# A change to a kernel

A Trainium2 kernel in raw Bass. Each change is traced through the code before it is run; then its result is given, and at the end why.

## The inputs

From the reference program:

~~~python
D_MODEL = 1024
BATCH = 1
SEQ = 256
DEPTH = 2
N_MIXERS = 4
RMS_EPS = 1e-6
LN_EPS = 1e-5
NEG_INF = -1e30
BIG = 1e9
D_FF = -(-8 * D_MODEL // (3 * 256)) * 256
CONV_WIDTH = 31
NSA_HEAD_DIM = 64
NSA_HEADS = D_MODEL // NSA_HEAD_DIM
NSA_KV_GROUPS = 4
NSA_CMP_BLOCK = 32
NSA_CMP_STRIDE = 16
NSA_SLC_BLOCK = 64
NSA_TOP_N = 16
NSA_LOCAL_BLOCKS = 2
NSA_WINDOW = 512
NSA_Q_CHUNK = 32
NSA_PROJ = NSA_HEADS * NSA_HEAD_DIM + 6 * NSA_KV_GROUPS * NSA_HEAD_DIM + 3 * NSA_HEADS
ROPE_THETA = 500000.0
ROPE_DIMS = NSA_HEAD_DIM // 4
S5_GROUP = 16
S5_STATE = 64
S5_N_GROUPS = D_MODEL // S5_GROUP
POOL_WINDOWS = (2, 4, 8, 16)
POOL_GROUP = D_MODEL // len(POOL_WINDOWS)
N_A_LAYERS = DEPTH // 2
N_B_LAYERS = DEPTH - N_A_LAYERS
N_META = 16
EPS = 1e-6
NEG_INF_2 = -1e30
D_FF_2 = 2816
GLA_HEADS = 4
GLA_DK = D_MODEL // 2 // GLA_HEADS
GLA_DV = D_MODEL // GLA_HEADS
GLA_QK = GLA_HEADS * GLA_DK
GLA_V = GLA_HEADS * GLA_DV
GLA_RANK = 16
GLA_TAU = 16.0
CHUNK = 64
N_Q_HEADS = 16
def setup_inputs(seed=0):
    out = dict(first_inputs(seed))
    for name, value in second_inputs(seed + 1).items():
        if name != "x":
            out[name + "_2"] = value
    return out
def setup_inputs(seed=0):
    import zlib
    import numpy as np
    out = dict(_drawn_inputs(seed))
    spreads = {}
    factors = {'nsa_q_gain': 8.0,
     'nsa_k_gain': 8.0,
     'nsa_cmp_pos': 6.304,
     'nsa_cmp_b1': 5.514,
     'gla_norm_2': 14.813,
     'kv_norm_2': 14.544,
     'swa_sinks_2': 48.154}
    for name, (base, spread) in spreads.items():
        noise = np.random.default_rng([zlib.crc32(name.encode()), seed]).standard_normal(out[name].shape)
        drawn = base * np.exp(spread * noise) if base else spread * noise
        out[name] = __import__('jax').numpy.asarray(drawn.astype(out[name].dtype))
    for name, factor in factors.items():
        out[name] = (out[name] * factor).astype(out[name].dtype)
    return out
~~~

## The kernel

This version passes the check below. Parts that the changes do not touch are left out, as marked.

~~~python
from contextlib import ExitStack
import numpy as np_
import concourse.bass as bass
from concourse import mybir
ALU = mybir.AluOpType
ACT = mybir.ActivationFunctionType
AX = mybir.AxisListType
F32 = mybir.dt.float32
F32R = mybir.dt.float32r
I32 = mybir.dt.int32
P = 128
D = 1024
KD = D // P
SEQ = 256
META = 16
L = SEQ + META
FF = 2816
KF = FF // P
# ... lines 19 to 25 stand in the diff
DH = 64
TWO_PI = (6.28125, 0.0019350051879882812, 3.019915981956752e-07)
PI_BELOW = 3.1415925
HALF_PI = 1.5707963267948966
NCMP = (SEQ - 32) // 16 + 1
FFN_A, FFN_B = 2 * KF, KD * KF_PARTS
STAGES = [("conv_in", 16), ("conv_out", 8), ("ffn0_a", FFN_A), ("ffn0_b", FFN_B),
          ("nsa_kv", 12), ("nsa_gate", 1), ("nsa_q", 8), ("nsa_out", 8), ("ffn1_a", FFN_A), ("ffn1_b", FFN_B),
          ("ffn2_a", FFN_A), ("ffn2_b", FFN_B),
          ("gla_lr", 1), ("gla_k", 4), ("gla_q", 4), ("gla_v", 8), ("gla_r", 8), ("gla_out", 8),
          ("ffn3_a", FFN_A), ("ffn3_b", FFN_B), ("kv", 4),
          ("ffn4_a", FFN_A), ("ffn4_b", FFN_B), ("swa_q", 8), ("swa_out", 8),
          ("ffn5_a", FFN_A), ("ffn5_b", FFN_B)]
BASE, TILE, SIZE = {}, {}, {}
HALVES = TILES = 0
for _name, _n in STAGES:
    BASE[_name], TILE[_name], SIZE[_name] = HALVES, TILES, _n
    HALVES += _n
    TILES += _n // KF_PARTS if _name.endswith("_b") else _n
PARAMS = [("mix0", 8), ("ffn0", 8), ("mix1", 8), ("ffn1", 8),
          ("conv_ba", 8), ("conv_bg", 8), ("conv_w", 8 * CONV), ("conv_b", 8), ("ln_g", 8), ("ln_b", 8),
          ("q_gain", 1), ("k_gain", 3), ("cmp_b1", 2), ("cmp_pos", 64),
          ("g2", 96), ("kv_norm", 8), ("gate_b", 4), ("gla_norm", 2), ("sinks", 16),
          ("inv_freq", 1), ("rope_sign", 1)]
COL = {}
_c = 0
for _name, _n in PARAMS:
# ... lines 53 to 58 left out
def last(name):
# ... lines 60 to 82 left out
def build(nc, a, out, upto):
    with ExitStack() as ctx:
        def sb(name, shape, dt=F32):
            return ctx.enter_context(nc.sbuf_tensor(name, shape, dt))
        def sem(name):
            return ctx.enter_context(nc.semaphore(name))
        x = sb("x", [P, KD, L])
        xh, xl = sb("xh", [P, KD, L], F32R), sb("xl", [P, KD, L], F32R)
# ... lines 91 to 98 left out
        ones, ones4 = sb("ones", [P, P]), sb("ones4", [P, P])
        eps = sb("eps", [P, 5])
        scr = sb("scr", [P, SCRATCH])
        acc = [ctx.enter_context(nc.psum_tensor(f"acc{i}", [P, 512], F32)) for i in range(4)]
        stat = ctx.enter_context(nc.psum_tensor("stat", [P, 512], F32))
        mix = [ctx.enter_context(nc.psum_tensor(f"mix{i}", [P, 512], F32)) for i in range(3)]
        const_ok = sem("const_ok")
        in_x, in_par = sem("in_x"), sem("in_par")
        raw_in = [sem(f"raw_in{i}") for i in range(RING)]
        w_hi, w_lo, used, acc_used = sem("w_hi"), sem("w_lo"), sem("used"), sem("acc_used")
        x_new = [sem("x_even"), sem("x_odd")]
        x_hi, x_lo = sem("x_hi"), sem("x_lo")
        sq_new, sum_ok, mean_ok, root_ok, rms_ok = (sem(n) for n in ("sq_new", "sum_ok", "mean_ok", "root_ok", "rms_ok"))
        y_new, t_new = sem("y_new"), sem("t_new")
        f_g, f_s, f_h, f_hi, f_lo = (sem(n) for n in ("f_g", "f_s", "f_h", "f_hi", "f_lo"))
        m_hi, m_lo = sem("m_hi"), sem("m_lo")
        out_ok = sem("out_ok")
        dve_step, act_step, pool_step = sem("dve_step"), sem("act_step"), sem("pool_step")
        def col(name, k=0):
            c = (COL[name] if isinstance(name, str) else name) + k
            return par[:, c:c + 1]
        def c0(u):
            return 0 if 4 <= u <= 7 else META
        def cg(u):
            return max(c0(u), c0(u + 1))
        def norm_of(u, post=False):
            return u if u < 5 else 5 + 2 * (u - 5) + (not post)
# ... lines 126 to 132 stand in the diff
            return v in [norm_of(u, True) for u in (5, 7, 8, 10)]
        mixers = {}
        cu = scr[:, 0:KD * (SEQ + CONV - 1)].rearrange("p (k t) -> p k t", k=KD)
        _o = KD * (SEQ + CONV - 1)
        cv = scr[:, _o:_o + KD * SEQ].rearrange("p (k t) -> p k t", k=KD)
        _o += KD * SEQ
        cw = scr[:, _o:_o + 4 * SEQ].rearrange("p (b k t) -> p b k t", b=2, k=2)
        _o = 8200
        cdiag = scr[:, _o:_o + 2 * PE_TAPS * P].rearrange("p (b n c) -> p b n c", b=2, n=PE_TAPS)
        c_u, c_diag, c_pe = sem("c_u"), sem("c_diag"), sem("c_pe")
        c_g, c_s, c_v, c_mu, c_d, c_sq, c_var, c_root, c_z, c_w, c_pad, c_tap = (
            sem(n) for n in ("c_g", "c_s", "c_v", "c_mu", "c_d", "c_sq", "c_var", "c_root", "c_z", "c_w", "c_pad", "c_tap"))
        def conv_pool(pool, step):
            pool.memset(cu[:, :, 0:CONV - 1], 0.0).then_inc(c_pad, 1)
        def conv_pe(pe, gemm, begin, opening):
            begin(0, ("conv_in", 0), ("conv_in", 1))
            for j in range(KD + 2):
                if 0 < j < KD:
                    gemm("conv_in", xh, xl, META, None, first=2 * j, last=2 * j + 2)
                if 0 < j <= KD:
                    pe.wait_ge(c_u, j)
                    pe.wait_ge(c_diag, j)
                    if j >= 3:
                        pe.wait_ge(c_v, j - 2)
                    for n in range(PE_TAPS):
                        s = CONV - PE_TAPS + n
                        ins = nc.tensor.matmul(mix[1 + j % 2][:, 0:SEQ], cdiag[:, j % 2, n, :], cu[:, j - 1, s:s + SEQ],
                                               start=(n == 0), stop=(n == PE_TAPS - 1))
# ... lines 161 to 170 left out
            gemm("conv_out", hh, hl, META, None, first=2)
        def conv_act(act, step, ahead, residual):
            def diagonals(j):
                if j >= 2:
                    act.wait_ge(c_pe, j - 1)
                for n in range(PE_TAPS):
                    ins = nc.scalar.activation(cdiag[:, (j + 1) % 2, n, :], ident[:], ACT.Copy,
                                               scale=col("conv_w", CONV * j + CONV - PE_TAPS + n))
# ... lines 179 to 205 left out
        def conv_dve(dve, step, ahead, tail):
# ... lines 207 to 210 left out
            def summed(j):
                dve.wait_ge(c_tap, (j + 1) * (CONV - PE_TAPS))
# ... lines 213 to 216 left out
            for j in range(KD):
# ... lines 218 to 224 left out
                dve.sem_inc(acc_used, 2)
# ... lines 226 to 231 left out
                for n in range(CONV - PE_TAPS):
# ... lines 233 to 289 left out
        def tables_dve(dve, step):
# ... lines 291 to 295 left out
            step(nc.vector.tensor_scalar(tint.bitcast(I32), tang, float(np_.float32(1 / (2 * np_.pi))), None, ALU.mult))
# ... lines 297 to 347 left out
        n_w, n_a, n_v, n_gate, n_sig, n_sq, n_mean, n_root, n_rec, n_perm, n_bc, n_used = (
            sem("n_" + s) for s in ("w", "a", "v", "gate", "sig", "sq", "mean", "root", "rec", "perm", "bc", "used"))
# ... lines 350 to 387 left out
        def nsa_pool_late(pool, step):
            pool.wait_ge(used, last("ffn0_b"))
# ... lines 390 to 404 left out
        def nsa_pe(pe, gemm, begin, opening):
# ... lines 406 to 427 left out
            for t in range(2, 12):
                gemm("nsa_kv", xh, xl, META, None, first=t, last=t + 1)
# ... lines 430 to 435 left out
            gemm("nsa_gate", xh, xl, META, None)
            for m in range(KD):
                gemm("nsa_q", xh, xl, META, None, first=m, last=m + 1)
# ... lines 439 to 443 left out
            pe.wait_ge(acc_used, TILE["nsa_q"] + 8)
# ... lines 445 to 448 left out
            for h in range(2):
                for c in range(2):
                    src = (nk, nv)[c]
                    for l in range(16):
                        ins = nc.tensor.matmul(acc[h][:, 32 * c:32 * c + 32], nw1[DH * h:DH * h + DH, c, l].rearrange("p s e -> p (s e)"),
                                               src[DH * h:DH * h + DH, 0:2, l:SEQ:16], start=(l == 0), stop=(l == 15))
                ins.then_inc(n_hid, 1)
            for c in range(2):
                ins = nc.tensor.matmul(acc[2][0:DH, c:c + 1], npb[0:DH, DH * c:DH * c + DH], nunit[0:DH, :], start=True, stop=True)
# ... lines 458 to 460 left out
            for h in range(2):
                pe.wait_ge(n_ev, 2 * h + 2)
                nc.tensor.matmul(acc[h][0:DH, 64:64 + 4 * NCMP], nfold, nev[:, h, :], start=True, stop=True).then_inc(n_fold, 1)
# ... lines 464 to 472 left out
            for b in range(2):
                for kt in range(2):
                    for t in range(2):
                        ins = nc.tensor.transpose((stat, acc[3])[b][:, 256 * kt + P * t:256 * kt + P * t + P],
# ... lines 477 to 479 left out
            for h in range(2):
                for t in range(2):
                    nc.tensor.matmul(acc[2][DH * h:DH * h + DH, 16 * t:16 * t + 16], nw2[0:DH, 0, :], nhk[0:DH, 2 * t + h, :],
# ... lines 483 to 488 left out
            for qt in range(2):
                for j in range(KD):
                    c = 256 * qt + 32 * j
                    ins = nc.tensor.matmul(acc[0][:, c:c + 32], nq[:, j, P * qt:P * qt + P], nkc[:, j // 4].rearrange("p h n -> p (h n)"),
                                           start=True, stop=True)
            ins.then_inc(n_cs, 1)
            def scores(n):
# ... lines 496 to 500 left out
                for qt in range(2):
                    ins = nc.tensor.matmul(acc[(n + 1) % 3][:, P * qt:P * qt + P * (qt + 1)], nq[DH * h:DH * h + DH, j, P * qt:P * qt + P],
                                           nk[DH * h:DH * h + DH, 2 + 2 * b + j // 4, 0:P * (qt + 1)], start=True, stop=True)
                ins.then_inc(n_s, 1)
            def turned(n):
# ... lines 506 to 510 left out
                dst = (acc[3], stat)[n % 2]
# ... lines 512 to 553 left out
            gemm("nsa_out", hh, hl, META, (m_lo, 8))
        def nsa_act(act, step, ahead, residual):
# ... lines 556 to 579 left out
            for h in range(2):
                act.wait_ge(n_hid, h + 1)
                nc.scalar.activation(nev[0:DH, h, :].rearrange("p (a n) -> p a n", a=4),
                                     acc[h][0:DH, 0:64].rearrange("p (a n) -> p a n", a=4)[:, :, 0:NCMP], ACT.Copy).then_inc(n_ev, 1)
                nc.scalar.activation(nev[DH:P, h, :].rearrange("p (a n) -> p a n", a=4),
                                     acc[h][DH:P, 0:64].rearrange("p (a n) -> p a n", a=4)[:, :, 1:NCMP + 1], ACT.Copy).then_inc(n_ev, 1)
# ... lines 586 to 588 left out
            for h in range(2):
                nc.scalar.activation(nhk[0:DH, h:4:2, 0:NCMP], acc[h][0:DH, 64:64 + 2 * NCMP].rearrange("p (t n) -> p t n", t=2),
                                     ACT.Gelu_apprx_tanh, bias=nbias[0:DH, 0:1]).then_inc(n_gelu, 1)
                for t in range(2):
                    src = acc[h][0:DH, 64 + NCMP * (2 + t):64 + NCMP * (3 + t)]
# ... lines 594 to 597 left out
            nc.scalar.activation(nvt[:, 1, :], acc[3][:, :], ACT.Copy).then_inc(n_vt, 1)
# ... lines 599 to 611 left out
            for n in range(len(UNITS)):
# ... lines 613 to 617 left out
                nc.scalar.activation(nPT[:, n % 2, :], (acc[3], stat)[n % 2][:, 0:384], ACT.Copy).then_inc(n_ptc, 1)
# ... lines 619 to 635 left out
        def nsa_dve(dve, step, ahead, tail):
# ... lines 637 to 655 left out
            for m in range(12):
# ... lines 657 to 666 left out
                dve.sem_inc(acc_used, 1)
# ... lines 668 to 673 left out
            dve.sem_inc(acc_used, 1)
            ahead(BASE["nsa_gate"])
            inverse(0)
            for m in range(KD):
# ... lines 678 to 682 left out
                dve.sem_inc(acc_used, 1)
# ... lines 684 to 691 left out
            nc.vector.tensor_tensor(nbias[0:DH, :], acc[2][0:DH, 0:2], par[0:DH, COL["cmp_b1"]:COL["cmp_b1"] + 2], ALU.add).then_inc(n_pos, 1)
# ... lines 693 to 698 left out
            for h in range(2):
                nc.vector.tensor_copy(nkc[DH * h:DH * h + DH, :, h, :], acc[2][DH * h:DH * h + DH, 0:32].rearrange("p (t n) -> p t n", t=2)) \
# ... lines 701 to 705 left out
            for h in range(2):
                s = ncs[:, h].rearrange("p a (j n) -> p a j n", j=KD)
                step(nc.vector.tensor_tensor(s, acc[0][:, :].rearrange("p (a j h n) -> p a j h n", a=2, j=KD, h=2)[:, :, :, h, :],
# ... lines 709 to 725 left out
            def least(n):
# ... lines 727 to 730 left out
                for qt in range(2):
                    s = slice(P * qt, P * qt + P * (qt + 1))
                    ins = nc.vector.tensor_tensor_reduce(nS[:, n % 2, s], acc[(n + 1) % 3][:, s], nmask[:, s], 1.0, 3e38, ALU.add,
# ... lines 734 to 782 left out
        gkr, gqr = (tg, ts), (tu, th)
        g_w, g_tri, g_lr, g_z, g_e, g_ln, g_ls, g_kr, g_b, g_bc, g_qr, g_dif, g_eq = (
# ... lines 785 to 789 left out
        TOK = ((0, META), (META, P), (META + P, P))
        CHUNKS = [(0, META, 0, 0)] + [(META + 64 * n, 64, 1 + n // 2, 64 * (n % 2)) for n in range(4)]
        def gla_pool(pool, step):
            pool.wait_ge(m_lo, 16)
            step(pool.memset(gwg[0:64, :], 0.0))
            pool.dma_start(gwg[0:16, :], a["w_gate"]).then_inc(g_w, 16)
            pool.dma_start(gwg[32:33, :], a["gate_row"]).then_inc(g_w, 16)
            step(pool.memset(gtri, 1.0))
            step(pool.affine_select(out=gtri, in_=gtri, compare_op=ALU.is_ge, fill=0.0, base=0, pattern=[[1, P]], channel_multiplier=-1))
            pool.memset(gtri[0:64, 64:P], 0.0).then_inc(g_tri, 1)
            pool.memset(gatt.rearrange("p b h n -> p (b h n)"), 0.0).then_inc(g_tri, 1)
        def gla_pool_late(pool, step):
            step(pool.memset(ghead, 0.0))
            pool.memset(ghead[:, 3:4], 1.0 / D).then_inc(g_late, 1)
            step(pool.memset(gsel, 0.0))
            pool.affine_select(out=gsel, in_=gsel, compare_op=ALU.not_equal, fill=1.0, base=0, pattern=[[-1, 4], [0, P]],
                               channel_multiplier=1).then_inc(g_late, 1)
            pool.wait_ge(g_rs, 8)
            for m in range(KD):
                pool.wait_ge(g_sq, m + 1)
                pool.tensor_tensor(y[:, m, :], y[:, m, :], sq[:, m, :], ALU.mult).then_inc(g_ys, 1)
        def gla_pe(pe, gemm, begin, opening):
            begin(5, ("gla_lr", 0), ("gla_k", 0))
            gemm("gla_k", xh, xl, 0, None, first=1, last=2)
            pe.wait_ge(g_w, 32)
            pe.wait_ge(g_lr, 2)
            for n, (s, w) in enumerate(TOK):
# ... lines 817 to 830 stand in the diff
                for e in range(2):
                    i = 2 * n + e
                    pe.wait_ge(g_v, 4 * e + 4)
                    if i >= 3:
                        pe.wait_ge(g_vc, i - 2)
                    for m in range(4):
                        ins = nc.tensor.transpose(mix[i % 3][0:w, P * m:P * m + P], y[:, 4 * e + m, s:s + w], ident[:])
                    ins.then_inc(g_vt, 1)
            pe.wait_ge(g_eq, 12)
            for n, (s, w) in enumerate(TOK):
                pe.wait_ge(g_vc, 4 + n)
                for h in range(4):
                    ins = nc.tensor.transpose(mix[n][0:w, P * h:P * h + P], gkk[:, h, s:s + w], ident[:])
                ins.then_inc(g_kt, 1)
            pe.wait_ge(acc_used, TILE["gla_r"])
            pe.wait_ge(g_kc, 3)
            def att(c):
                s, w, n, base = CHUNKS[c]
                if c >= 2:
                    pe.wait_ge(g_attc, c - 1)
                for h in range(4):
                    ins = nc.tensor.matmul(acc[c % 2][base:base + w, 64 * h:64 * h + w], gk[:, h, s:s + w], gq[:, h, s:s + w],
                                           start=True, stop=True)
                ins.then_inc(g_att, 1)
            def kv(c):
                s, w, n, base = CHUNKS[c]
                if c:
# ... lines 858 to 864 left out
            for c, (s, w, n, base) in enumerate(CHUNKS):
                if c + 1 < 5:
                    att(c + 1)
                if c < 4:
                    gemm("gla_r", xh, xl, 0, None, first=2 * c, last=2 * c + 1)
# ... lines 870 to 872 left out
                for h in range(4):
                    if h == 2 and c < 4:
                        gemm("gla_r", xh, xl, 0, None, first=2 * c + 1, last=2 * c + 2)
                    if c:
                        pe.wait_ge(g_S, 4 * (c - 1) + h + 1)
                    for v in range(2):
                        dst = acc[2 + c % 2][:, 64 * (2 * h + v):64 * (2 * h + v) + w]
# ... lines 880 to 887 left out
            for h in range(4):
                pe.wait_ge(g_sq, 2 * h + 2)
                for v in range(2):
                    ins = nc.tensor.matmul(mix[0][0:4, 0:L], ghead[:, 3 - h:7 - h], gsq[:, 2 * h + v, :],
                                           start=(h == 0 and v == 0), stop=(h == 3 and v == 1))
            ins.then_inc(g_mean, 1)
            pe.wait_ge(g_S, 16)
            pe.wait_ge(g_inv, 1)
            for h in range(4):
                nc.tensor.matmul(spread_bank(h)[:, 0:L], gsel[:, h, :], ry[0:4, :], start=True, stop=True).then_inc(g_spread, 1)
            opening((("gla_out", 0), ("gla_out", 1)), hh, hl, 0, (m_lo, 16))
            gemm("gla_out", hh, hl, 0, None, first=2)
        def spread_bank(h):
            return (mix[1], mix[2], stat, mix[0])[h]
        def gla_act(act, step, ahead, residual):
            ahead(BASE["gla_lr"])
            ahead(BASE["gla_k"])
            act.wait_ge(g_z, 1)
            for n, (s, w) in enumerate(TOK):
                nc.scalar.activation(ge[0:w, n, :], mix[n][0:w, :], ACT.Abs).then_inc(g_e, 1)
            ahead(BASE["gla_k"] + 1)
            for n, (s, w) in enumerate(TOK):
                act.wait_ge(g_e, n + 1)
                nc.scalar.activation(ge[0:w, n, :], ge[0:w, n, :], ACT.Exp, scale=-1.0).then_inc(g_e, 1)
            act.wait_ge(g_e, 6)
            for n, (s, w) in enumerate(TOK):
# ... lines 914 to 920 stand in the diff
                src = (mix + [stat])[h][:, 0:L]
# ... lines 922 to 929 stand in the diff
            nc.scalar.activation(gdec.rearrange("p h t -> p (h t)"), gdec.rearrange("p h t -> p (h t)"), ACT.Exp, scale=1.0 / 16).then_inc(g_dec, 1)
            for m in range(KD):
                ahead(BASE["gla_v"] + m)
            for i in range(6):
                n, e = divmod(i, 2)
                act.wait_ge(g_vt, i + 1)
                w = TOK[n][1]
                nc.scalar.activation(gv[0:w, n, 512 * e:512 * e + 512], mix[i % 3][0:w, :], ACT.Copy).then_inc(g_vc, 1)
            for n in range(3):
                act.wait_ge(g_kt, n + 1)
                w = TOK[n][1]
                nc.scalar.activation(gkt[0:w, n, :], mix[n][0:w, :], ACT.Copy).then_inc(g_kc, 1)
            for c, (s, w, n, base) in enumerate(CHUNKS):
                for m in range(2 * c, min(2 * c + 2, KD)):
                    ahead(BASE["gla_r"] + m)
                    act.wait_ge(g_r, m + 1)
                    nc.scalar.activation(sq[:, m, :], sq[:, m, :], ACT.Silu).then_inc(g_rs, 1)
                act.wait_ge(g_o, c + 1)
                nc.scalar.activation(y[:, :, s:s + w], acc[2 + c % 2][:, :].rearrange("p (m t) -> p m t", m=8)[:, :, 0:w], ACT.Copy).then_inc(g_oc, 1)
            act.wait_ge(g_oc, 5)
            for m in range(KD):
                nc.scalar.activation(gsq[:, m, :], y[:, m, :], ACT.Square).then_inc(g_sq, 1)
            act.wait_ge(g_mean, 1)
            nc.scalar.activation(groot, mix[0][0:4, 0:L], ACT.Sqrt, scale=4.0, bias=eps[0:4, 0:1]).then_inc(g_root, 1)
            for m in range(KD):
                act.wait_ge(g_f, m + 1)
                nc.scalar.activation(hh[:, m, :], y[:, m, :], ACT.Copy).then_inc(m_hi, 1)
            for m in range(KD):
                residual(6, m, BASE["gla_out"] + m)
        def gla_dve(dve, step, ahead, tail):
            def evac(name, m, out_, signal, count, scale=None):
                b = BASE[name] + m
                dve.wait_ge(used, b + 1)
                src = bank(name, m)[:, 0:L]
                if scale is None:
                    ins = nc.vector.tensor_tensor(out_, src, rx[:], ALU.mult)
                else:
                    ins = nc.vector.scalar_tensor_tensor(out_, src, scale, rx[:], ALU.mult, ALU.mult)
                ins.then_inc(signal, 1)
                dve.wait_ge(signal, count)
                dve.sem_inc(acc_used, 1)
                ahead(b)
            evac("gla_lr", 0, ry[:], g_lr, 1)
# ... lines 973 to 985 stand in the diff
                v = gb[:, h, META:].rearrange("p (c t) -> p c t", c=4)
                nc.vector.tensor_tensor(gkk[:, h, META:].rearrange("p (c t) -> p c t", c=4), v[:, :, 63:64].to_broadcast([P, 4, 64]), v,
                                        ALU.subtract).then_inc(g_dif, 1) if h == 3 else \
                    nc.vector.tensor_tensor(gkk[:, h, META:].rearrange("p (c t) -> p c t", c=4), v[:, :, 63:64].to_broadcast([P, 4, 64]), v,
                                            ALU.subtract)
            nc.vector.tensor_tensor(gkk[:, :, 0:META], gb[:, :, META - 1:META].to_broadcast([P, 4, META]), gb[:, :, 0:META],
                                    ALU.subtract).then_inc(g_dif, 1)
            nc.vector.tensor_copy(gdec, gb[:, :, META - 1:L:64]).then_inc(g_dif, 1)
            for m in range(KD):
                evac("gla_v", m, y[:, m, :], g_v, m + 1)
                if m < 4:
                    r, q = gkr[m // 2][:, m % 2, :], gqr[m // 2][:, m % 2, :]
                    dve.wait_ge(g_e, 15)
                    nc.vector.tensor_tensor(gq[:, m, :], gq[:, m, :], q, ALU.mult).then_inc(g_eq, 1)
                    nc.vector.tensor_tensor(gk[:, m, :], gk[:, m, :], r, ALU.mult).then_inc(g_eq, 1)
                    nc.vector.tensor_tensor(gkk[:, m, :], gkk[:, m, :], r, ALU.mult).then_inc(g_eq, 1)
            dve.wait_ge(sum_ok, norm_of(5) + 1)
            dve.wait_ge(g_dec, 1)
            def masked(c):
                s, w, n, base = CHUNKS[c]
                dve.wait_ge(g_att, c + 1)
                if c >= 2:
                    dve.wait_ge(g_o, c - 1)
                rows = slice(base, base + w)
                mask = gtri[rows, base:base + w].bitcast(I32).unsqueeze(1).to_broadcast([w, 4, w])
                nc.vector.copy_predicated(gatt[rows, c % 2, :, 0:w], mask,
                                          acc[c % 2][rows, 0:256].rearrange("p (h t) -> p h t", h=4)[:, :, 0:w]).then_inc(g_attc, 1)
            masked(0)
            for c in range(5):
                if c + 1 < 5:
                    masked(c + 1)
                if c < 4:
# ... lines 1018 to 1028 left out
                    for m in (2 * c, 2 * c + 1):
                        evac("gla_r", m, sq[:, m, :], g_r, m + 1)
# ... lines 1031 to 1061 left out
        kv_hi, kv_lo, s_kv, s_q, s_perm, s_k, s_tr, s_v, s_mask, s_nk = (
            sem("s_" + n) for n in ("kvhi", "kvlo", "kv", "q", "perm", "k", "tr", "v", "mask", "nk"))
# ... lines 1064 to 1075 left out
        def kv_pe(pe, gemm, opening, mean):
            opening((("kv", 0), ("kv", 1)), hh, hl, 0, (kv_lo, 0))
            gemm("kv", hh, hl, 0, None, first=2, last=3)
            mean(norm_of(7), c0(7))
            gemm("kv", hh, hl, 0, None, first=3)
        def kv_act(act, k):
            nc.scalar.activation(hh[:, k, :], x[:, k, :], ACT.Copy, scale=col("kv_norm", k)).then_inc(kv_hi, 1)
        def kv_low(dve, k):
            dve.wait_ge(kv_hi, k + 1)
            nc.vector.scalar_tensor_tensor(hl[:, k, :], x[:, k, :], col("kv_norm", k), hh[:, k, :].bitcast(F32), ALU.mult, ALU.subtract).then_inc(kv_lo, 1)
        def kv_dve(dve, ahead):
            for m in range(4):
                b = BASE["kv"] + m
                dve.wait_ge(used, b + 1)
                nc.vector.tensor_tensor((sk, svt)[m // 2][:, m % 2, :], bank("kv", m)[:, 0:L], rx[:], ALU.mult).then_inc(s_kv, 1)
                dve.wait_ge(s_kv, m + 1)
                dve.sem_inc(acc_used, 1)
                ahead(b)
        def swa_pe(pe, gemm, begin, opening):
            begin(8, ("swa_q", 0), ("swa_q", 1))
            pe.wait_ge(s_kv, 4)
            for m in range(2):
                ins = nc.tensor.matmul(mix[1 + m][:, 0:L], rot[:], sk[:, m, :], start=True, stop=True)
                ins.then_inc(s_perm, 1)
            pe.wait_ge(root_ok, norm_of(8) + 1)
            for kt in range(2):
                for t in range(2):
                    nc.tensor.transpose(stat[:, 256 * kt + P * t:256 * kt + P * t + P], svt[:, t, META + P * kt:META + P * kt + P], ident[:])
            for t in range(2):
                ins = nc.tensor.transpose(mix[0][0:META, P * t:P * t + P], svt[:, t, 0:META], ident[:])
            ins.then_inc(s_tr, 1)
            def perm(m):
# ... lines 1108 to 1116 stand in the diff
                pe.wait_ge(s_k, 2 + j + 1)
                if n >= 2:
                    pe.wait_ge(s_min, n - 1)
                for qt, (c, e, q) in enumerate(SQ):
                    ins = nc.tensor.matmul(acc[n % 2][:, c:c + e], sq_q[DH * h:DH * h + DH, j, q:q + P], sk[DH * h:DH * h + DH, j // 4, 0:e],
                                           start=True, stop=True)
                ins.then_inc(s_s, 1)
            def turned(n):
                pe.wait_ge(s_p, n + 1)
                if n >= 2:
                    pe.wait_ge(s_ptc, n - 1)
                if n:
                    pe.wait_ge(s_pmc, n)
                for d, s in ((0, META), (P, 144 + META), (2 * P, 144 + META + P)):
                    nc.tensor.transpose(acc[2 + n % 2][:, d:d + P], sP[:, n % 2, s:s + P], ident[:])
                for qt in range(2):
                    ins = nc.tensor.transpose(stat[0:META, P * qt:P * qt + P], sP[:, n % 2, 144 * qt:144 * qt + META], ident[:])
                ins.then_inc(s_pt, 1)
            def values(n):
                j, h = SUNITS[n]
                g = 2 * (j // 4) + h
                dst = mix[j % 2][DH * h:DH * h + DH]
                if j >= 2 and h == 0:
                    pe.wait_ge(m_lo, 24 + j - 1)
                elif j < 2:
                    pe.wait_ge(s_k, 4)
                pe.wait_ge(s_ptc, n + 1)
                w = slice(DH * g, DH * g + DH)
                nc.tensor.matmul(dst[:, 0:SEQ], sv[:, 0, w], sPT[:, n % 2, 0:SEQ], start=True, stop=False)
                nc.tensor.matmul(dst[:, P:SEQ], sv[:, 1, w], sPT[:, n % 2, SEQ:SEQ + P], start=False, stop=False)
                pe.wait_ge(s_pmc, n + 1)
                nc.tensor.matmul(dst[:, 0:SEQ], sv[0:META, 2, w], sPM[0:META, n % 2, :], start=False, stop=True).then_inc(s_o, 1)
            scores(0)
            for n in range(len(SUNITS) + 1):
                if n + 1 < len(SUNITS):
# ... lines 1152 to 1158 stand in the diff
                elif t < KD:
                    perm(t)
                if n < len(SUNITS):
                    turned(n)
            gemm("swa_out", hh, hl, META, (m_lo, 24))
        def turn_bank(i):
            return mix[1 + i % 2] if i < 4 else mix[2]
        def swa_act(act, step, ahead, residual):
# ... lines 1167 to 1173 stand in the diff
                head = 2 * j + h
                act.wait_ge(s_min, n + 1)
                if n >= 2:
                    act.wait_ge(s_pt, n - 1)
                b = 2 * (n % 2)
                for qt, (c, e, q) in enumerate(SQ):
                    nc.scalar.activation(sP[:, n % 2, c:c + e], sS[:, n % 2, c:c + e], ACT.Exp, scale=-1.0, bias=sstat[:, b + qt:b + qt + 1],
                                         accum_out=sstat[:, 8 + b + qt:9 + b + qt]).then_inc(s_exp, 1)
                nc.scalar.activation(sstat[:, 16 + b:18 + b], sstat[:, b:b + 2], ACT.Exp, bias=col("sinks", head)).then_inc(s_es, 1)
            exps(0)
            for n in range(len(SUNITS)):
                if n + 1 < len(SUNITS):
                    exps(n + 1)
                act.wait_ge(s_pt, n + 1)
# ... lines 1188 to 1195 stand in the diff
            for m in range(KD):
                residual(9, m, BASE["swa_out"] + m)
        def swa_dve(dve, step, ahead, tail):
            def rotated(i, v, w, tab):
                dve.wait_ge(s_perm, i + 1)
                if i:
                    dve.wait_ge(s_k, i)
                step(nc.vector.tensor_tensor(snt[:, 0:w], turn_bank(i)[:, 0:w], sinT[:, tab:], ALU.mult))
                step(nc.vector.tensor_tensor(v, v, cosT[:, tab:], ALU.mult))
                nc.vector.tensor_tensor(v, v, snt[:, 0:w], ALU.add).then_inc(s_k, 1)
            nc.vector.tensor_scalar(snk, par[:, COL["sinks"]:COL["sinks"] + 16], -1.0, None, ALU.mult).then_inc(s_nk, 1)
            for m in range(2):
                rotated(m, sk[:, m, :], L, SEQ)
            def query(m):
                b = BASE["swa_q"] + m
                dve.wait_ge(used, b + 1)
                nc.vector.scalar_tensor_tensor(sq_q[:, m, :], bank("swa_q", m)[:, 0:SEQ], -0.125, rx[:, META:], ALU.mult, ALU.mult).then_inc(s_q, 1)
                dve.wait_ge(s_q, m + 1)
                dve.sem_inc(acc_used, 1)
            query(0)
# ... lines 1216 to 1223 stand in the diff
                j, h = SUNITS[n]
                dve.wait_ge(s_s, n + 1)
                if n >= 2:
                    dve.wait_ge(s_es, n - 1)
                b = 2 * (n % 2)
                for qt, (c, e, q) in enumerate(SQ):
                    ins = nc.vector.tensor_tensor_reduce(sS[:, n % 2, c:c + e], acc[n % 2][:, c:c + e], smask[:, c:c + e], 1.0,
                                                         snk[:, 2 * j + h:2 * j + h + 1], ALU.add, ALU.min, sstat[:, b + qt:b + qt + 1])
                ins.then_inc(s_min, 1)
            least(0)
            for n in range(len(SUNITS)):
                b = 2 * (n % 2)
                dve.wait_ge(s_es, n + 1)
                tot = sstat[:, 24:26]
                if n:
                    dve.wait_ge(s_p, n)
                step(nc.vector.tensor_tensor(tot, sstat[:, 8 + b:10 + b], sstat[:, 16 + b:18 + b], ALU.add))
                step(nc.vector.reciprocal(tot, tot))
                for qt, (c, e, q) in enumerate(SQ):
                    ins = nc.vector.tensor_scalar(sP[:, n % 2, c:c + e], sP[:, n % 2, c:c + e], tot[:, qt:qt + 1], None, ALU.mult)
# ... lines 1244 to 1250 stand in the diff
                    rotated(2 + t, sq_q[:, t, :], SEQ, SEQ + META)
                if n % 2 == 1 and n > 1:
                    attn_lo(dve, n // 2 - 1, 3)
                dve.wait_ge(s_pt, n + 1)
                if n >= 2:
                    dve.wait_ge(s_o, n - 1)
                nc.vector.tensor_copy(sPM[0:META, n % 2, :], stat[0:META, 0:SEQ]).then_inc(s_pmc, 1)
                if t < KD and n % 2 == 1:
                    ahead(BASE["swa_q"] + t)
            attn_lo(dve, KD - 1, 3)
            for m in range(KD):
                tail(9, m, "swa_out", BASE["swa_out"] + m)
        mixers["pool"][8], mixers["pe"][8], mixers["act"][8], mixers["dve"][8] = swa_pool, swa_pe, swa_act, swa_dve
        block = ctx.enter_context(nc.Block())
        @block.sync
        def _(sp):
            for s in range(RING):
                if s == 2:
                    sp.wait_ge(in_x, 32)
                sp.dma_start(raw[:, s, :], a["w"][s]).then_inc(raw_in[s], 16)
            with sp.Fori(1, HALVES // RING) as i:
                for s in range(RING):
                    sp.wait_ge(w_lo, RING * i - RING + s + 1)
                    sp.dma_start(raw[:, s, :], a["w"][bass.ds(RING * i + s, 1)].rearrange("a p n -> p (a n)")) \
                        .then_inc(raw_in[s], 16)
            for n in range(HALVES // RING * RING, HALVES):
# ... lines 1277 to 1328 left out
        def _(pe):
            pe.wait_ge(const_ok, 7)
            def half(h, q, name, t, part, hi, lo, c, kt, wait):
                pe.wait_ge(w_lo, h.n + 1)
                if part == 0 and q is not None:
                    pe.wait_ge(acc_used, q - (1 if name == "gla_r" else 3))
# ... lines 1335 to 1344 left out
            def gemm(name, hi, lo, c, wait, kt=KD, first=0, last=None):
                parts = -(-kt // KD)
                last = SIZE[name] // parts if last is None else last
                def tiles(i, ts):
                    for t in ts:
                        for part in range(parts):
                            b = BASE[name] + t * parts + part
                            q = TILE[name] + t + 8 * i
                            if isinstance(q, int) and q < 4:
                                q = None
                            half(Half(b, i * (2 * parts)), q, name, t, part, hi, lo, c, kt,
                                 wait if t == 0 else None)
                peel = min(4, last) if first else 0
                tiles(0, range(first, peel))
                first = max(first, peel)
                rounds = (last - first) // 8
                if rounds > 1:
                    with pe.Fori(0, rounds) as i:
                        tiles(i, range(first, first + 8))
                    first += 8 * rounds
                tiles(0, range(first, last))
            def opening(pair, hi, lo, c, wait):
                for name, t in pair:
                    pe.wait_ge(w_lo, BASE[name] + t + 1)
                    if TILE[name] + t >= 4:
                        pe.wait_ge(acc_used, TILE[name] + t - 3)
# ... lines 1371 to 1387 left out
            def begin(u, *pair):
                opening(pair, xh, xl, cg(u), (x_lo, 8 * u))
                mean(norm_of(u), c0(u))
            for u in range(0, upto):
                f = FFN_AFTER.get(u)
                if u == 7:
                    kv_pe(pe, gemm, opening, mean)
                    gemm("ffn4_a", xh, xl, cg(u), (x_lo, 8 * u))
                elif f is not None:
                    begin(u, (f"ffn{f}_a", 0), (f"ffn{f}_a", 1))
                    gemm(f"ffn{f}_a", xh, xl, cg(u), None, first=2)
                else:
                    mixers["pe"][u](pe, gemm, begin, opening)
                if f is not None:
                    gemm(f"ffn{f}_b", hh, hl, cg(u), (f_lo, KF * f), KF)
# ... lines 1403 to 1405 left out
        def _(act):
# ... lines 1407 to 1412 left out
            def ahead(b, i=0):
                if not isinstance(i, int) or b + RING * i + RING < HALVES:
                    split(Half(b + RING, i))
            def x_parts(u, k):
# ... lines 1417 to 1421 left out
                if u < upto:
                    nc.scalar.activation(xh[:, k, c:], x[:, k, c:], ACT.Copy, scale=col(NEXT_GAIN[u], k)).then_inc(x_hi, 1)
# ... lines 1424 to 1428 left out
            def ffn(f, u):
# ... lines 1430 to 1435 left out
                def two(i, first):
                    for t in range(2):
# ... lines 1438 to 1442 left out
                        elif not first:
# ... lines 1444 to 1503 left out
        def _(dve):
# ... lines 1505 to 1509 left out
            def ahead(b, i=0):
                if not isinstance(i, int) or b + RING * i + RING < HALVES:
                    split(Half(b + RING, i))
            def low_x(u, k):
                if u < upto:
                    c = c0(u)
                    dve.wait_ge(x_hi, 8 * u + k + 1)
                    nc.vector.scalar_tensor_tensor(xl[:, k, c:], x[:, k, c:], col(NEXT_GAIN[u], k),
                                                   xh[:, k, c:].bitcast(F32), ALU.mult, ALU.subtract).then_inc(x_lo, 1)
# ... lines 1519 to 1548 left out
            def ffn(f, u):
# ... lines 1550 to 1555 left out
                def two(i, first):
                    for t in range(2):
# ... lines 1558 to 1562 left out
                        dve.sem_inc(acc_used, 1)
# ... lines 1564 to 1566 left out
                        elif not first:
                            low_h(i - 1, 1)
                        dve.wait_ge(used, Half(b + 1, i).n + 1)
                        nc.vector.tensor_tensor(tu[:, t, c:], bank(name, 2 * t + 1)[:, 0:L - c], rx[:, c:],
                                                ALU.mult).then_inc(acc_used, 1)
                        dve.wait_ge(acc_used, TILE[name] + 4 * i + 2 * t + 2)
# ... lines 1573 to 1589 left out
            def tail(u, m, name, b):
# ... lines 1591 to 1598 left out
                dve.sem_inc(acc_used, 1)
# ... lines 1600 to 1643 left out
def kernel(upto=10, **t):
# ... lines 1645 to 1653 left out
    by_name = {
# ... lines 1655 to 1657 left out
        "gla_lr": _tiles(gla[:, 3072:]), "gla_k": _tiles(gla[:, 512:1024]), "gla_q": _tiles(gla[:, :512]),
        "gla_v": _tiles(gla[:, 1024:2048]), "gla_r": _tiles(gla[:, 2048:3072]), "gla_out": _tiles(t["gla_w_out_2"][0]),
        "kv": _tiles(t["w_kv_2"]), "swa_q": _tiles(t["swa_w_q_2"][0][:, hcols]), "swa_out": _tiles(t["swa_w_out_2"][0][hcols]),
# ... lines 1661 to 1702 left out
~~~

## The check

Each version is built for the chip and then run in the instruction-level simulator with its race detector on. The run must end, and the outputs must be finite and agree with the reference within bounds. A version can fail by a data race, a semaphore race, a deadlock, NaN or inf, wrong values, a read of memory that it has not written, or a refusal by the build. The simulator fills memory that was never written with NaN and refuses most reads of bytes that still belong to an earlier tile. The race detector takes semaphore waits and drains, with what follows from them, as order. Queue order serves between TensorE's matmuls and transposes, except in the row-tile case below; on another engine it does not order a compute instruction's write after an earlier compute instruction's read, whatever the distance. It also counts as data races, when nothing orders them, two engines on one PSUM bank and 32-partition quadrant, reads included; two matmuls from different row tiles of one tiling mode into one bank and quadrant; and two Pool instructions in which different Q7 cores both read or both write the same 16 partitions, the cores being counted from each operand's start partition. A wait on an engine's compute instruction covers its earlier compute instructions. Most reads of SBUF or PSUM bytes last written under another tensor's name are refused, padding included.

## Change 1, to the kernel above

~~~diff
--- before.py
+++ after.py
@@ -19,7 +19,7 @@
 KF_PARTS = -(-KF // KD)
 RING = 4
 CONV = 31
-PE_TAPS = 15
+PE_TAPS = 16
 BIG = 1e30
 ROPE = 16
 THETA = 500000.0
@@ -126,7 +126,7 @@
         def bank(name, t):
             if name == "gla_r":
                 return mix[t % 2]
-            return mix[2] if name == "swa_q" and t >= 2 else acc[(TILE[name] + t) % 4]
+            return mix[2] if name == "swa_q" and t >= 3 else acc[(TILE[name] + t) % 4]
         def updated(u, k):
             return 4 * (u - 1) + k // 2 + 1
         def halved(v):
@@ -817,14 +817,14 @@
                 ins = nc.tensor.matmul(mix[n][0:w, :], ry[0:33, s:s + w], gwg[0:33, :], start=True, stop=True)
             ins.then_inc(g_z, 1)
             gemm("gla_k", xh, xl, 0, None, first=2)
-            gemm("gla_q", xh, xl, 0, None, last=2)
+            gemm("gla_q", xh, xl, 0, None, last=3)
             pe.wait_ge(g_ls, 3)
             pe.wait_ge(g_tri, 2)
             for h in range(4):
                 for n, (s, w) in enumerate(TOK):
                     ins = nc.tensor.matmul((mix + [stat])[h][:, s:s + w], gls[0:w, n, P * h:P * h + P], gtri[0:w, 0:w], start=True, stop=True)
                 ins.then_inc(g_b, 1)
-            gemm("gla_q", xh, xl, 0, None, first=2)
+            gemm("gla_q", xh, xl, 0, None, first=3)
             gemm("gla_v", xh, xl, 0, None)
             pe.wait_ge(g_bc, 4)
             for n, (s, w) in enumerate(TOK):
@@ -914,7 +914,7 @@
                 nc.scalar.activation(ge[0:w, n, :], ge[0:w, n, :], ACT.Ln, bias=1.0).then_inc(g_ln, 1)
             for m in range(2, 4):
                 ahead(BASE["gla_k"] + m)
-            for m in range(2):
+            for m in range(3):
                 ahead(BASE["gla_q"] + m)
             for h in range(4):
                 act.wait_ge(g_b, h + 1)
@@ -922,8 +922,8 @@
                 nc.scalar.activation(gb[:, h, :], src, ACT.Copy).then_inc(g_bc, 1)
                 nc.scalar.activation(gq[:, h, :], src, ACT.Exp, scale=1.0 / 16).then_inc(g_e, 1)
                 nc.scalar.activation(gk[:, h, :], src, ACT.Exp, scale=-1.0 / 16).then_inc(g_e, 1)
-                if h < 2:
-                    ahead(BASE["gla_q"] + 2 + h)
+                if h == 0:
+                    ahead(BASE["gla_q"] + 3)
             act.wait_ge(g_bc, 4)
             act.wait_ge(g_dif, 3)
             nc.scalar.activation(gkk.rearrange("p h t -> p (h t)"), gkk.rearrange("p h t -> p (h t)"), ACT.Exp, scale=1.0 / 16).then_inc(g_e, 1)
@@ -973,13 +973,14 @@
             nc.vector.memset(ry[32:33, :], 1.0).then_inc(g_lr, 1)
             for m in range(4):
                 evac("gla_k", m, gkr[m // 2][:, m % 2, :], g_kr, m + 1)
-            evac("gla_q", 0, gqr[0][:, 0, :], g_qr, 1, float(P) ** -0.5)
+            for m in range(2):
+                evac("gla_q", m, gqr[0][:, m, :], g_qr, m + 1, float(P) ** -0.5)
             for m in range(4):
                 if m:
                     n, w = m - 1, TOK[m - 1][1]
                     dve.wait_ge(g_ln, n + 1)
                     nc.vector.scalar_tensor_tensor(gls[0:w, n, :], mix[n][0:w, :], 0.0, ge[0:w, n, :], ALU.min, ALU.subtract).then_inc(g_ls, 1)
-            for m in range(1, 4):
+            for m in range(2, 4):
                 evac("gla_q", m, gqr[m // 2][:, m % 2, :], g_qr, m + 1, float(P) ** -0.5)
             dve.wait_ge(g_bc, 4)
             for h in range(4):
@@ -1108,9 +1109,10 @@
                 pe.wait_ge(s_q, m + 1)
                 pe.wait_ge(s_k, m + 1)
                 nc.tensor.matmul(turn_bank(2 + m)[:, 0:SEQ], rot[:], sq_q[:, m, :], start=True, stop=True).then_inc(s_perm, 1)
-            perm(0)
-            perm(1)
-            pe.wait_ge(acc_used, TILE["swa_q"] + 2)
+            gemm("swa_q", xh, xl, META, None, first=2, last=3)
+            for m in range(3):
+                perm(m)
+            pe.wait_ge(acc_used, TILE["swa_q"] + 3)
             pe.wait_ge(s_v, 2)
             def scores(n):
                 j, h = SUNITS[n]
@@ -1152,7 +1154,7 @@
                     scores(n + 1)
                 if n:
                     values(n - 1)
-                t = n // 2 + 2
+                t = n // 2 + 3
                 if t < KD and n % 2 == 0:
                     pe.wait_ge(s_k, t + 2)
                     gemm("swa_q", xh, xl, META, None, first=t, last=t + 1)
@@ -1167,7 +1169,7 @@
             act.wait_ge(s_tr, 1)
             nc.scalar.activation(sv[:, 0:2, :].rearrange("p a n -> p (a n)"), stat[:, :], ACT.Copy).then_inc(s_v, 1)
             nc.scalar.activation(sv[0:META, 2, :], mix[0][0:META, 0:256], ACT.Copy).then_inc(s_v, 1)
-            for m in range(2):
+            for m in range(3):
                 ahead(BASE["swa_q"] + m)
             def exps(n):
                 j, h = SUNITS[n]
@@ -1188,8 +1190,8 @@
                 if n >= 2:
                     act.wait_ge(s_o, n - 1)
                 nc.scalar.activation(sPT[:, n % 2, :], acc[2 + n % 2][:, 0:384], ACT.Copy).then_inc(s_ptc, 1)
-                if n % 2 == 0 and n // 2 + 2 < KD:
-                    ahead(BASE["swa_q"] + n // 2 + 2)
+                if n % 2 == 0 and n // 2 + 3 < KD:
+                    ahead(BASE["swa_q"] + n // 2 + 3)
                 if n % 2 == 0 and n:
                     attn_hi(act, n // 2 - 1, s_o, n)
             attn_hi(act, KD - 1, s_o, len(SUNITS))
@@ -1216,8 +1218,10 @@
             ahead(BASE["swa_q"])
             query(1)
             ahead(BASE["swa_q"] + 1)
-            for m in range(2):
+            query(2)
+            for m in range(3):
                 rotated(2 + m, sq_q[:, m, :], SEQ, SEQ + META)
+            ahead(BASE["swa_q"] + 2)
             dve.wait_ge(s_nk, 1)
             dve.wait_ge(s_mask, 3)
             def least(n):
@@ -1244,7 +1248,7 @@
                 ins.then_inc(s_p, 1)
                 if n + 1 < len(SUNITS):
                     least(n + 1)
-                t = n // 2 + 2
+                t = n // 2 + 3
                 if t < KD and n % 2 == 0:
                     query(t)
                 elif t < KD:
~~~

### Trace

1. Hunks in order.
 - `PE_TAPS` 15 to 16: `cdiag` in `scr`, PE tap matmuls on `mix[1 + j % 2]`, ACT diagonals, DVE tap count and the `c_tap` thresholds.
 - `bank`: swa_q tile 2 leaves `mix[2]` for `acc[(TILE + 2) % 4]`.
 - PE gla: gla_q split 2+6/first=2 becomes last=3/first=3 (two hunks' lines).
 - ACT gla: `ahead` for gla_q 0..2 before the `g_b` loop, gla_q 3 inside it.
 - DVE gla: gla_q 1 is evacuated before the `g_ls` work.
 - PE swa: gemm of tile 2 and `perm(2)` move ahead of `scores(0)`; the wait becomes `TILE["swa_q"] + 3`.
 - PE, ACT, DVE swa loops: `t = n // 2 + 3`; `ahead` and `query` follow.
 - DVE prologue: `query(2)`, three `rotated`, then `ahead(swa_q + 2)`.

2. Conv. `cdiag` starts at 8200 and grows from 2*15*128 = 3840 to 4096 floats, ending at 12296. The rows before it end at 2288 + 2048 + 1024 = 5360. `SCRATCH` is in left-out lines, so the fit cannot be formed; growth is 1 KiB per partition. PE taps read `s = CONV - PE_TAPS + n`, n = 0..15, so s = 15..30, and `cu[..., 30:286]` is the last slice of a row of 286: in bounds. ACT scales use the same offset, conv_w columns 15..30 of each group. DVE runs n = 0..14, and `summed` waits (j+1)*15. The taps split 15 + 16 = 31, none twice. Any literal in the DVE tap body is unseen.

3. Tile numbers. KF = 22, KF_PARTS = 3; FFN_A is 44 tiles, FFN_B 24 halves or 8 tiles. Running sum: conv 24, ffn0 76, nsa to 105, ffn1 157, ffn2 209, gla_lr 209, gla_k 210, gla_q 214, gla_v 218, gla_r 226, gla_out 234, ffn3_a 242, ffn3_b 286, kv 294, ffn4_a 298, ffn4_b 342, swa_q 350, swa_out 358.

4. gla_q moved early. Does tile 2 find a free bank and can PE block? Tile 216 sits in acc[0], last held by gla_k tile 212. `pe.wait_ge(acc_used, q - ...3)` gives acc_used >= 213, met when DVE evacuates gla_k 2, which needs only `used`. DVE then evacuates gla_k 3, gla_q 0 and gla_q 1; all are produced on PE before `pe.wait_ge(g_ls, 3)`. DVE's `ahead(gla_q + 1)` prepares a gla_v half, for which ACT's part is `ahead(gla_q + 1)`, placed before `act.wait_ge(g_b, h + 1)`. ACT's gla_q 2 call concerns a half PE uses before `g_ls`. No cycle closes here; `split` itself is unseen.

5. gla counts. `g_qr` rises 1, 2 early, then 3, 4; `evac` waits `m + 1` each time. `gqr[0][:, 1, :]` and `gqr[1]` keep their indices. ACT calls 0, 1, 2, then 3 at h == 0: each half once.

6. swa_q tile 2's new bank. 350 % 4 = 2, so tiles 0, 1, 2 lie in acc[2], acc[3], acc[0]. Tile 352 waits acc_used >= 349, which is tile 348's release (ffn4_b, also acc[0]). Is `scores(0)`, which writes `acc[n % 2]` = acc[0], held until `query(2)` has read it? `pe.wait_ge(acc_used, TILE["swa_q"] + 3)` wants 353, and `query` raises acc_used only after `dve.wait_ge(s_q, m + 1)`. Ordered. `turned(0)` writes acc[2] and acc[3], released at 351 and 352.

7. Prologue perms, with `turn_bank(i)` = `mix[1 + i % 2] if i < 4 else mix[2]`. The sk rotations take i = 0 in mix[1] and i = 1 in mix[2]. `perm(m)` uses i = 2 + m:
 - perm(0), i = 2: mix[1]; waits s_q >= 1, s_k >= 1. rotated(0) read mix[1] and made s_k 1.
 - perm(1), i = 3: mix[2]; waits s_k >= 2. rotated(1) read mix[2] and made it 2.
 - perm(2), i = 4: mix[2]; waits s_q >= 3, s_k >= 3.
 Who must finish with mix[2] before perm(2)? It is rotated(3), reading perm(1)'s product.

8. Does s_k >= 3 cover that read? DVE runs query(0), query(1), query(2) (s_q = 3), then rotated(2), rotated(3), rotated(4). rotated(i) ends with `.then_inc(s_k, 1)`, so s_k is 3 at the end of rotated(2) and 4 at the end of rotated(3). rotated(3) first passes `dve.wait_ge(s_perm, 4)` and `dve.wait_ge(s_k, 3)`, then issues `tensor_tensor(snt[:, 0:w], turn_bank(i)[:, 0:w], ...)`, a read of mix[2] columns 0:256. PE's perm(2) is freed by the very same s_k = 3 and writes mix[2] columns 0:256 with `start=True`.

9. Could another wait stand between? Between perm(1) and perm(2) PE has only the two waits inside `perm`. `gemm("swa_q", ..., first=2, last=3)` comes before all three perms, and its waits concern `w_lo` and acc_used. s_q >= 3 is met before rotated(2) starts. The loop's `pe.wait_ge(s_k, t + 2)`, which gave s_k >= 4 for t = 2, now starts at t = 3 and is issued later. Nothing orders the write after the read. A PE write against a VectorE read of one bank and quadrant is the collision the Trainium skill describes on its PSUM page, which the hardware does not arbitrate. perm(1)'s product can also be overwritten before rotated(3) takes it, so values are at risk too.

10. Remaining loop. At n = 0, t = 3: PE waits s_k >= 5, so rotated(4) has finished with mix[2] before tile 3 is written there; `query(3)` reads it and perm(3) waits s_q >= 4. The last is t = 7 at n = 8, 9. ACT `ahead` runs 3..7 at even n, DVE `ahead` at odd n: each half once. s_perm reaches 5 after the prologue, and rotated(4) waits 5 and s_k >= 4: no deadlock.

11. Weighing. Step 8's fault does not depend on any schedule: the write to mix[2] and the read of mix[2] hang on the same semaphore value with no order between them. Possible wrong values follow from it and rank behind. The unseen `SCRATCH` size and conv tap body leave a small chance of an earlier refusal or other fault. The forecast is a data race on mix[2] between perm(2) and rotated(3).

Verdict before the run: it fails with a data race (chance of passing: 4 in 100).

### Result

The version failed with a data race.

~~~text
PsumBankConflict: PSUM bank conflict (core 0): PE WRITE(mix2) and the earlier DVE READ(mix2) both use PSUM bank 7, partitions 0-31, and nothing orders them: the earlier instruction is DVE instruction #1714 and engine PE is only synchronized with DVE instructions through #1713.
Prior Instruction I-16186 : DVE TensorTensor wait:S[s_k]>=3 out=[dt.float32@scr_set+2320:[[12360, 128], [1, 256]]] in=[dt.float32@mix2_set:[[512, 128], [1, 256]], dt.float32@sinT_set+272:[[528, 128], [1, 256]]] op=AluOpType.mult  update:S[dve_step]++1
Current Instruction I-8974 :  PE Matmult wait:S[s_k]>=3 out=[dt.float32@mix2_set:[[512, 128], [1, 256]]] in=[dt.float32@y_set+560:[[2176, 128], [1, 256]], dt.float32@rot_set:[[128, 128], [1, 128]]] start_tensor_calc=True stop_tensor_calc=True tile_size=(128, 128) tile_position=(0, 0)  update:S[s_perm]++1
~~~

## Trying a fix

Step 8 found this fault. DVE #1714, the TensorTensor reading mix2 after s_k >= 3, is the first instruction of rotated(3); the PE Matmult is perm(2). PE's synchronisation stops at #1713. The repair here supplies a wait for s_k >= 4 before perm(2).

~~~diff
--- before.py
+++ after.py
@@ -1111,6 +1111,8 @@
                 nc.tensor.matmul(turn_bank(2 + m)[:, 0:SEQ], rot[:], sq_q[:, m, :], start=True, stop=True).then_inc(s_perm, 1)
             gemm("swa_q", xh, xl, META, None, first=2, last=3)
-            for m in range(3):
-                perm(m)
+            perm(0)
+            perm(1)
+            pe.wait_ge(s_k, 4)
+            perm(2)
             pe.wait_ge(acc_used, TILE["swa_q"] + 3)
             pe.wait_ge(s_v, 2)
~~~

rotated(3) raises s_k to 4 only after its last addition, so perm(2) then follows its read of mix[2]. rotated(3) needs only perm(1), already issued, and rotated(4) waits for s_perm >= 5, so no cycle closes. No count changes. The scr row of 12360 in the message holds cdiag, which ends at 12296. A later fault in the attention loop, or bounds missed through left-out lines, remains a small risk. Chance of passing: 90 in 100.

The patched version passed the check.

The pass confirms the wait: `perm(2)` now follows `rotated(3)`'s read of `mix[2]`, though the patched version was not run on a chip. It cures the fault. It gives up the overlap of `perm(2)` with `rotated(3)`. The bank choice is another place: `i < 5` in `turn_bank` would put index 4 in `mix[1]`, whose reader ended at `s_k` 3 (not run).

## Why change 1 failed

The rule, from the simulator's message and the Trainium skill's PSUM page: a TensorE write and a VectorE read of one bank and quadrant need an order. Before the change, tile 2 went through the loop, whose `pe.wait_ge(s_k, t + 2)` supplied it.

A chip could return wrong values, since the page says that the hardware does not arbitrate and that colliding reads return wrong data. Here the product may also be overwritten unread (not run).

The trace in hindsight. Steps 7 to 9 decided it: the shared `mix[2]`, the shared value 3 and the lost wait for 4.

False: step 1, "gla_q split 2+6"; `("gla_q", 4)` gives 2+2, now 3+1, and both of its changed lines stand in one hunk, not in "two hunks' lines". Step 6, "`turned(0)` writes acc[2] and acc[3]"; `acc[2 + n % 2]` gives acc[2] alone, with stat, and acc[3] belongs to `turned(1)`.

Step 2 left `SCRATCH` open; the row stride of `scr` in the message settles that `cdiag` fits. The pass of the patched version bears out, in the simulator, the unseen tap body of step 2 and the left-out `split` on which step 4 rested. The overwrite named in step 9 is absent from the patched version, because the same wait removes it.

To carry over. When a tile is hoisted out of a loop into a prologue, list the waits that the loop gave it. Where two successive writes now share a PSUM bank, check that the second waits for the count raised after the first's reader, not the count that starts that reader.
